# A change to a kernel

A Trainium2 kernel in raw Bass. Each change is traced through the code before it is run; then its result is given, and at the end why.

## The inputs

From the reference program:

~~~python
D_MODEL = 1024
BATCH = 1
SEQ = 512
DEPTH = 1
DEC_BATCH = 1
DEC_SEQ = 64
PAST_LEN = 512
CHUNK = 64
MIX_WIDTH = D_MODEL
R_WIDTH = MIX_WIDTH // 2
R_HEAD = 64
R_HEADS = R_WIDTH // R_HEAD
DECAY_LORA = 64
AAA_LORA = 64
GATE_LORA = 128
R_PROJ = 3 * R_WIDTH + DECAY_LORA + AAA_LORA + GATE_LORA
R_GN_EPS = R_HEAD * 1e-5
M_WIDTH = MIX_WIDTH - R_WIDTH
M_HEADDIM = 64
M_HEADS = M_WIDTH // M_HEADDIM
M_GROUPS = 2
M_STATE = 64
CONV_W = 4
CONV_DIM = M_WIDTH + 2 * M_GROUPS * M_STATE
M_PROJ = M_WIDTH + CONV_DIM + M_HEADS
IN_PROJ = R_PROJ + M_PROJ
N_KEYS = 128
N_EXPERTS = N_KEYS * N_KEYS
P_HEADS = 8
P_QDIM = 256
P_TOPK = 16
PEER_BLOCK = 256
NORM_EPS = 1e-6
kernel_name = 'hymba_rwkv7_mamba2_peer_stream_step'
~~~

The reference program's inputs, by name, type and shape:

~~~text
x_prompt: float32 [1, 512, 1024]
x_sample: float32 [1, 64, 1024]
state_rwkv_shift: float32 [1, 1, 1792]
state_rwkv_wkv: float32 [1, 1, 8, 64, 64]
state_mamba_conv: float32 [1, 1, 3, 768]
state_mamba_ssm: float32 [1, 1, 8, 64, 64]
norm1_w: float32 [1, 1024]
w_in: float32 [1, 1024, 3080]
rwkv_mu: float32 [1, 1792]
rwkv_w0: float32 [1, 512]
rwkv_w2: float32 [1, 64, 512]
rwkv_a0: float32 [1, 512]
rwkv_a2: float32 [1, 64, 512]
rwkv_g2: float32 [1, 128, 512]
rwkv_k_k: float32 [1, 512]
rwkv_k_a: float32 [1, 512]
rwkv_r_k: float32 [1, 8, 64]
rwkv_ln_w: float32 [1, 512]
rwkv_ln_b: float32 [1, 512]
mamba_conv_w: float32 [1, 4, 768]
mamba_conv_b: float32 [1, 768]
mamba_dt_bias: float32 [1, 8]
mamba_A_log: float32 [1, 8]
mamba_D: float32 [1, 8]
mamba_norm_w: float32 [1, 512]
w_out: float32 [1, 1024, 1024]
norm2_w: float32 [1, 1024]
peer_w_q: float32 [1, 1024, 2048]
peer_sub_keys: float32 [1, 2, 128, 128]
peer_u: float32 [1, 16384, 1024]
peer_v: float32 [1, 16384, 1024]
final_norm_w: float32 [1024]
~~~

## The kernel

This version passes the check below. Parts that the changes do not touch are left out, as marked.

~~~python
from contextlib import ExitStack
import numpy as np
import concourse.bass as bass
from concourse import mybir
F32 = mybir.dt.float32
F32R = mybir.dt.float32r
U32 = mybir.dt.uint32
ALU = mybir.AluOpType
ACT = mybir.ActivationFunctionType
AX_X = mybir.AxisListType.X
P = 128
D_MODEL = 1024
# ... lines 13 to 17 left out
R_WIDTH = 512
M_WIDTH = 512
HEADS = 8
HD = 64
# ... lines 22 to 82 left out
def bc(ap, axis, shape):
    return ap.unsqueeze(axis).broadcast_to(shape)
# ... lines 85 to 89 left out
    def __init__(self, core, ctx, name, x=None):
# ... lines 91 to 105 left out
    def sem(self, name):
        return self.ctx.enter_context(self.nc.semaphore(name))
# ... lines 108 to 111 left out
        self.sem, self.n = sem, 0
# ... lines 113 to 119 left out
class Gemm:
    def __init__(self, core, ctx, name, acts, count, dram, banks=(0, 1, 2, 3)):
        self.acts = acts
        self.core, self.count, self.dram, self.banks = core, count, dram, banks
# ... lines 124 to 135 left out
    def split_high(self, act, c):
# ... lines 137 to 139 left out
        act.activation(self.wh[:, c % 2, :], self.raw[:, c % 3, :], ACT.Copy).then_inc(self.high, 1)
# ... lines 141 to 144 left out
    def multiply(self, pe, c, ready=None):
# ... lines 146 to 151 left out
        for half, dt in order:
            if ready is not None and half == 0:
                pe.wait_ge(ready[0], ready[1] + dt + 1)
            cols, w = slice(half * HALF, (half + 1) * HALF), slice(dt * P, (dt + 1) * P)
# ... lines 156 to 160 left out
class Norm:
    def __init__(self, core, ctx, name, acts, which, halves, bank, sq=None):
        self.acts = acts
        self.core, self.which, self.halves, self.b = core, which, halves, bank
# ... lines 165 to 172 left out
        core, ctx, name = self.core, self.ctx, self.name
# ... lines 174 to 195 left out
    def act_high(self, act):
        for dt in range(DT):
            act.wait_ge(self.scaled, self.b9 + dt + 2)
            act.activation(self.acts.hi[:, dt, :], self.y[:, dt % 2, :], ACT.Copy).then_inc(self.high, 1)
    def dve(self, dve):
        dve.wait_ge(self.summed, self.b8 + DT)
        for half in range(2):
            cols = slice(half * HALF, (half + 1) * HALF)
# ... lines 204 to 231 left out
def project_in(core, following):
    nc, a = core.nc, core.a
    with ExitStack() as ctx:
# ... lines 235 to 263 left out
        with nc.Block() as block:
# ... lines 265 to 313 left out
            def _(act):
# ... lines 315 to 330 left out
                for c in range(NCT):
                    act.wait_ge(gemm.done, c + 1)
                    a0, a1 = gemm.out(c, 0), gemm.out(c, 1)
                    n1 = SEQ - HALF
                    if c < RT:
# ... lines 336 to 338 left out
                        act.activation(row[:, SEQ + 1:SEQ + 2], shift_in[:, c:c + 1], ACT.Copy)
                        act.activation(row[:, 1:1 + HALF], a0, ACT.Copy)
                        act.activation(row[:, 1 + HALF:1 + SEQ], a1[:, 0:n1], ACT.Copy)
                        act.activation(row[:, SEQ + 2:], a1[:, n1:], ACT.Copy).then_inc(gemm.taken, 1)
                    elif c < RT + XT_:
# ... lines 344 to 348 left out
                        act.activation(row[:, g + SEQ:g + SEQ + g], cst[:, x, :], ACT.Copy)
                        act.activation(row[:, g:g + HALF], a0, ACT.Copy)
                        act.activation(row[:, g + HALF:g + SEQ], a1[:, 0:n1], ACT.Copy)
                        act.activation(row[:, g + SEQ + g:], a1[:, n1:], ACT.Copy).then_inc(gemm.taken, 1)
                        if x >= 1:
                            silu(x - 1)
                    elif c < RT + XT_ + ZT:
# ... lines 356 to 359 left out
                        act.activation(out[:, c % 3, HALF:TOK], a1, ACT.Silu).then_inc(gemm.taken, 1)
                    else:
                        act.activation(dts[:, 0, 0:HALF], a0[0:8, :], ACT.Identity, bias=dtp[:, 0:1]).then_inc(dtc, 1)
                        act.activation(dts[:, 0, HALF:], a1[0:8, :], ACT.Identity, bias=dtp[:, 0:1]).then_inc(gemm.taken, 1)
                        act.wait_ge(gemm.taken, NCT)
                        link(act.activation(dts[:, 1, :], dts[:, 0, :], ACT.Abs))
                        link(act.activation(dts[:, 2, :], dts[:, 1, :], ACT.Exp, scale=-1.0))
# ... lines 367 to 370 left out
            def _(dve):
# ... lines 372 to 386 left out
                for x in range(XT_):
                    c = RT + x
                    dve.wait_ge(gemm.taken, c + 1)
                    row = px[:, x % 2, :]
                    dve.tensor_copy(conv_out[:, x, 0, :], row[:, SEQ:SEQ + CONV_W - 1]).then_inc(tails, 1)
                    link(dve.tensor_scalar(tmp[:, 0, :], row[:, 0:XWIN], cw[:, x, 0:1], None, ALU.mult))
                    if x >= 1:
                        dve.wait_ge(silued, x)
                    link(dve.scalar_tensor_tensor(out=tmp[:, 1, :], in0=row[:, 1:1 + XWIN], scalar=cw[:, x, 1:2],
                                                  in1=tmp[:, 0, :], op0=ALU.mult, op1=ALU.add))
                    link(dve.scalar_tensor_tensor(out=tmp[:, 0, :], in0=row[:, 2:2 + XWIN], scalar=cw[:, x, 2:3],
                                                  in1=tmp[:, 1, :], op0=ALU.mult, op1=ALU.add))
                    dve.scalar_tensor_tensor(out=tmp[:, 1, :], in0=row[:, 3:3 + XWIN], scalar=cw[:, x, 3:4],
                                             in1=tmp[:, 0, :], op0=ALU.mult, op1=ALU.add).then_inc(conved, 1)
                    dve.wait_ge(conved, x + 1)
                    dve.tensor_copy(conv_out[:, x, 1, :], row[:, XWIN:XWIN + CONV_W - 1]).then_inc(mixed, 1)
                dve.wait_ge(mixed, RT + XT_)
                dve.wait_ge(dtc, 2)
                link(dve.tensor_scalar(dts[:, 0, :], dts[:, 0, :], 0.0, None, ALU.max))
# ... lines 406 to 416 stand in the diff
                j = i + {"A": 1, "Y": 0, "S": 0, "C": -1}[name[0]]
                if 0 <= j < NT:
                    parts.append((name, j))
        parts.append(("B5", i))
    return parts + [(f"C{n}", NT - 1) for n in range(1, 5)]
def last_level(i):
    return LEVELS if TILES[i][1] == P else LEVELS - 1
def mixer_jobs():
    jobs = []
    for part, i in tile_parts():
        one = {
            "A1": [("k", "act"), ("w", "dve"), ("a", "dve"), ("r", "act"), ("v", "act"), ("g", "act"),
                   ("mb", "act"), ("mx", "act"), ("mz", "act")],
            "A2": [("cinc", "act"), ("cexc", "act"), ("dec", "act"), ("cs", "dve"), ("cb0", "dve"), ("cb1", "dve")],
            "A4": [("cst0", "dve"), ("cst1", "dve")],
            "B1": [("bT", "act"), ("kT", "act"), ("aT", "act"), ("rT", "act")]
                  + [(f"{name}{e}", "dve") for name in ("ab", "m") for e in range(2)]
                  + [(f"al{e}", "act") for e in range(2) if TILES[i][1] == P],
            "S1": [("ak0", "dve"), ("ak1", "dve")],
            "S2": [("rb0", "dve"), ("rb1", "dve")],
            "S3": [("rk0", "act"), ("rk1", "act")],
            "B5": [("y", "act"), ("om", "act"), ("u", "act"), ("o", "act"), ("s", "dve")],
            "C4": [("or", "act")],
        }.get(part, [])
        if part[0] == "L":
# ... lines 442 to 444 left out
            one += {1: [("yo0", "dve"), ("yo1", "dve")], 2: [("yd", "dve")], 3: [("st", "dve")]}.get(n, [])
        jobs += [(name, i, taker) for name, taker in one]
    return jobs
class Banks:
    def __init__(self, core, jobs):
        self.core = core
        self.done = core.sem("banks_done")
        self.taken = {"act": core.sem("banks_taken_act"), "dve": core.sem("banks_taken_dve")}
        self.number, self.order, count = {}, [], {"act": 0, "dve": 0}
        for n, (name, i, taker) in enumerate(jobs):
            count[taker] += 1
            self.number[name, i] = n
            self.order.append((self.taken[taker], count[taker]))
# ... lines 458 to 470 left out
    def wait_taken(self, eng, name, i):
        eng.wait_ge(*self.order[self.number[name, i]])
def mix(core, params, om):
    nc, a = core.nc, core.a
    with ExitStack() as ctx:
# ... lines 476 to 480 left out
        wa = sb("wa_sigmoid", P, 2, R_WIDTH)
        einc, eneg, eexc = (sb(n, P, HEADS, HD) for n in ("e_inc", "e_neg", "e_exc"))
        dec2 = sb("decay_cols", P, 2, 4, 2)
        kk, km = sb("kk", P, HEADS, HD), sb("k_mod", P, HEADS, HD)
        bh2, kh2 = (sb(n, P, 2, R_WIDTH) for n in ("b_hat", "k_hat"))
        ah, rh = (sb(n, P, R_WIDTH) for n in ("a_hat", "r_hat"))
        bT, kT, aT, rT = (sb(n, P, 4, P) for n in ("b_hatT", "k_hatT", "a_hatT", "r_hatT"))
# ... lines 488 to 492 left out
        s0d = sb("s_mid_pairs", P, 4, 2, HD)
        st = sb("wkv_states", P, 5, 4, HD)
        us = sb("u_sol", P, HEADS, HD)
        os_ = sb("o_tok", P, HEADS, HD)
        t0, t1, t4 = (sb(n, P, HEADS, HD) for n in ("tmp_a", "bonus_prod", "bonus_v"))
        ys = t0
# ... lines 499 to 510 left out
        ym, t2 = sb("y_mamba", P, HEADS, HD), sb("tmp_c", P, HEADS, HD)
        t5 = sb("state_tmp", P, 4, HD)
        msmall = sb("msmall", P, 4, HEADS)
        pm_in, xbc_in = sb("pm_in", P, 2, RT, P), sb("xbc_in", P, 2, XT_, P)
        z_in, dt_in = sb("z_in", P, 2, ZT, P), sb("dt_in", 8, 2, 2, P)
        b = Banks(core, mixer_jobs())
        rows_in = [core.sem(f"tile_rows_in{n}") for n in range(2)]
        inner = core.sem("inner_acts")
        par_in = params.loaded
        zeroed = core.sem("states_zeroed")
        tanhs = core.sem("wa_sigmoids")
        states = core.sem("states_ready")
        hats = core.sem("hats")
        mt_rdy = core.sem("mT_ready")
        x_rdy, xt_rdy = core.sem("inv_first"), core.sem("invT_first")
        s0d_rdy = core.sem("s_mid_pairs_ready")
        exps = core.sem("exps_ready")
        dab_rdy = core.sem("dA_rows_ready")
        seg_exp = core.sem("segments_exp")
        l_rdy = core.sem("weights_ready")
        cse = core.sem("cs_exps")
# ... lines 532 to 537 stand in the diff
        bonus_sum = core.sem("bonus_summed")
        ksq = core.sem("key_squared")
        skip = core.sem("skip_ready")
        ysq = core.sem("mamba_squared")
        om_rdy, or_rdy = core.sem("mamba_out_ready"), core.sem("rwkv_out_ready")
        bonus, bonus_v = core.sem("bonus_products"), core.sem("bonus_times_v")
        yinv, ginv = core.sem("mamba_inverse_root"), core.sem("group_inverse_root")
        stored = core.sem("states_stored")
        into = [1, 0, 1, 2, 4]
        frm = [0, 1, 0, 1, 3]
        def b_over(eng, i):
            b.wait_taken(eng, "s", i)
            b.wait_taken(eng, "om", i)
            eng.wait_ge(states, i + 1)
            eng.wait_ge(bonus_v, i + 1)
        def a_over(eng, i):
            eng.wait_ge(hats, 4 * (i + 1))
            eng.wait_ge(l_rdy, 2 * (i + 1))
            eng.wait_ge(xdt_rdy, 2 * (i + 1))
            eng.wait_ge(bonus_sum, i + 1)
# ... lines 558 to 564 left out
        def b_fence(eng, i):
            if i:
                b_over(eng, i - 1)
        def run_parts(parts):
            for part, i in tile_parts():
                if part in parts:
                    parts[part](i, *TILES[i])
        def scale_outputs(eng, link, i, T):
# ... lines 573 to 576 left out
            link(eng.tensor_tensor(o, o, bc(small_b[0:T, 6, :], 2, [T, HEADS, HD]), ALU.mult))
# ... lines 578 to 581 left out
        with nc.Block() as block:
            @block.sync
            def _(sp):
# ... lines 585 to 592 left out
                sp.dma_start(st[:, 3, :, :], a["wkv_in"]).then_inc(par_in, 16)
# ... lines 594 to 599 left out
                sp.dma_start(a["wkv_out"][:, 0], st[:, 2, :, :]).then_inc(stored, 16)
                sp.dma_start(a["ssm_out"][:, 0], ht[:, 2, :, :]).then_inc(stored, 16)
                sp.dma_start(a["wkv_out"][:, 1], st[:, 4, :, :]).then_inc(stored, 16)
# ... lines 603 to 605 left out
            def _(pe):
# ... lines 607 to 622 left out
                def a1(i, tok, T, rc, xc):
# ... lines 624 to 641 left out
                def a2(i, tok, T, rc, xc):
# ... lines 643 to 645 left out
                    for name, m in (("cinc", C_DINC), ("cexc", C_DEXC)):
                        o = b.start(pe, name, i)
                        b.finish(pe.matmul(o[0:T, :], cst[0:T, m:m + T], wa[0:T, 0, :], start=True, stop=True))
                    o = b.start(pe, "dec", i)
                    for n in range(4):
                        ins = pe.matmul(o[:, 2 * n:2 * n + 2], wa[0:T, 0, n * P:(n + 1) * P],
# ... lines 652 to 659 left out
                    for g in range(2):
                        o = b.start(pe, f"cb{g}", i)
                        gs = slice(g * HD, (g + 1) * HD)
                        b.finish(pe.matmul(o[0:T, 0:T], xbi[gs, 4], xbi[gs, 5], start=True, stop=True))
                def a4(i, tok, T, rc, xc):
# ... lines 665 to 667 left out
                def scores(name, i, T, lhs, rhs):
                    o = [b.start(pe, f"{name}{e}", i) for e in range(2)]
                    for q in range(4):
                        for e in range(2):
                            es = slice(e * HD, (e + 1) * HD)
                            ins = pe.matmul(o[e][0:T, q * T:(q + 1) * T], lhs[es, q, 0:T], rhs[es, q, 0:T],
                                            start=True, stop=True)
                            if q == 3:
                                b.finish(ins)
                def blocks(name, i, T, lhs, rhs):
                    o = [b.start(pe, f"{name}{e}", i) for e in range(2)]
                    for q in range(4):
                        for e in range(2):
                            es = slice(e * HD, (e + 1) * HD)
                            for d in range(T // HALF_T):
                                ds = slice(d * HALF_T, (d + 1) * HALF_T)
                                ins = pe.matmul(o[e][ds, q * HALF_T:(q + 1) * HALF_T], lhs[es, q, ds], rhs[es, q, ds],
                                                start=True, stop=True)
                            if q == 3:
                                b.finish(ins)
                def by_block(o, T, lhs, rhs, at=0):
                    for q in range(4):
                        for d in range(T // HALF_T):
                            ds = slice(d * HALF_T, (d + 1) * HALF_T)
                            ins = pe.matmul(o[ds, at + q * HALF_T:at + (q + 1) * HALF_T], lhs[ds, q, :], rhs[ds, q, :],
# ... lines 693 to 699 stand in the diff
                        for q in range(4):
                            ins = pe.transpose(o[:, q * T:(q + 1) * T], src[0:T, q * P:(q + 1) * P], ident[0:T, 0:T])
                        b.finish(ins)
                    b.wait_taken(pe, "aT", i)
                    blocks("ab", i, T, bT, aT)
                    blocks("m", i, T, aT, bT)
                    if T == P:
                        lo, hi = slice(0, HALF_T), slice(HALF_T, P)
                        o = [b.start(pe, f"al{e}", i) for e in range(2)]
                        for q in range(4):
                            for e in range(2):
                                es = slice(e * HD, (e + 1) * HD)
                                ins = pe.matmul(o[e][lo, q * HALF_T:(q + 1) * HALF_T], bT[es, q, lo], aT[es, q, hi],
                                                start=True, stop=True)
                                if q == 3:
                                    b.finish(ins)
# ... lines 716 to 724 stand in the diff
                        xbi = xbc_in[:, i % 2, :, 0:T]
                        for e in range(2):
                            if n == 1:
                                pe.wait_ge(x_rdy, 2 * i + e + 1)
                                pe.wait_ge(xt_rdy, 2 * i + e + 1)
                            else:
                                b.wait_taken(pe, f"x{n - 1}{e}", i)
                            b.finish(by_block(b.start(pe, f"q{n}{e}", i), T, mT[:, e], inv[:, e, 0]))
                        for e in range(2):
                            b.wait_taken(pe, f"q{n}{e}", i)
                            o = b.start(pe, f"x{n}{e}", i)
                            by_block(o, T, inv[:, e, 1], pq[:, e])
                            b.finish(by_block(o, T, pq[:, e], inv[:, e, 1], 4 * HALF_T))
                        if n == 1:
                            if i not in (0, 4):
                                b.wait_taken(pe, "st", i - 1)
                            for g in range(2):
                                gs = slice(g * HD, (g + 1) * HD)
                                o = b.start(pe, f"yo{g}", i)
                                b.finish(pe.matmul(o[0:T, 0:4 * HD], xbi[gs, 5], ht[gs, frm[i], :, :],
# ... lines 745 to 753 left out
                        if n == 3:
                            o = b.start(pe, "st", i)
                            for g in range(2):
                                gs = slice(g * HD, (g + 1) * HD)
# ... lines 758 to 761 left out
                def join(i, tok, T, rc, xc):
                    lo, hi = slice(0, HALF_T), slice(HALF_T, P)
# ... lines 764 to 775 left out
                def b5(i, tok, T, rc, xc):
                    vt, bh, kh = vt2[:, i % 2], bh2[:, i % 2], kh2[:, i % 2]
                    last = last_level(i)
                    pe.wait_ge(s0d_rdy, 2 * (i + 1))
                    cols = [slice(h * HD, (h + 1) * HD) for h in range(HEADS)]
                    def pair_state(o, lhs, q, first):
                        pe.matmul(o[0:T, q * P:(q + 1) * P], lhs[:, q, 0:T],
                                  s0d[:, q].rearrange("p e d -> p (e d)"), start=first, stop=False,
# ... lines 784 to 803 left out
                    outs("om", i, T, ym)
# ... lines 805 to 807 left out
                    for q in range(4):
                        pair_state(o, rT, q, q == 0)
# ... lines 810 to 835 left out
                run_parts({"A1": a1, "A2": a2, "A4": a4, "B1": b1, "S1": s1, "S2": s2, "S3": s3, "B5": b5, "C4": c4,
                           **{f"L{n}": level(n) for n in range(1, LEVELS)}, f"L{LEVELS}": join})
            @block.scalar
            def _(act):
                act.wait_ge(par_in, 7 * 16)
                def take(name, i, dst, cols, func=ACT.Copy, **kw):
# ... lines 842 to 845 left out
                def a1(i, tok, T, rc, xc):
# ... lines 847 to 853 left out
                    for n in range(2):
                        b.wait_taken(act, ("w", "a")[n], i)
                        act.activation(wa[0:T, n, :], wa[0:T, n, :], ACT.Sigmoid).then_inc(tanhs, 1)
                    take("r", i, rt[0:T], 512)
                    take("v", i, vt[0:T], 512)
                    take("g", i, gt[0:T], 512)
                    take("mb", i, mbt[0:T, :], P + 16)
                    take("mx", i, mxt[0:T], 512)
                    take("mz", i, mzt[0:T], 512)
                def a2(i, tok, T, rc, xc):
                    o = b.get(act, "cinc", i)
                    o3 = o[0:T, :].rearrange("p (h d) -> p h d", d=HD)
                    act.activation(eneg[0:T], o3, ACT.Exp, scale=-1.0).then_inc(exps, 1)
                    b.took(act.activation(einc[0:T], o3, ACT.Exp), "cinc", i)
                    take("cexc", i, eexc[0:T], 512, ACT.Exp)
                    take("dec", i, dec2[:, i % 2, :, :], 8, ACT.Exp)
                    b.wait_taken(act, "cs", i)
                    act.activation(ecs2[0:T, i % 2], csv[0:T], ACT.Exp).then_inc(cse, 1)
                    act.activation(hdec2[0:HD, i % 2, :], msmall[0:HD, 0, 0:4], ACT.Exp).then_inc(cse, 1)
                    act.activation(hdec2[HD:P, i % 2, :], msmall[HD:P, 0, 4:8], ACT.Exp).then_inc(cse, 1)
                    act.wait_ge(knorm_in, i + 1)
                    act.activation(small[0:T, 1, :], small[0:T, 0, :], ACT.Sqrt).then_inc(knorm, 1)
                def a4(i, tok, T, rc, xc):
                    for g in range(2):
                        b.wait_taken(act, f"cst{g}", i)
# ... lines 879 to 885 stand in the diff
                        if T == P:
                            take(f"al{e}", i, mL[:, e], 4 * HALF_T)
                def s3(i, tok, T, rc, xc):
                    for e in range(2):
                        take(f"rk{e}", i, rk[0:T, e, :, 0:T], 4 * T)
                def last_blocks(name, i, e, T):
                    o = b.get(act, name, i)[:, :].rearrange("p (x q t) -> p x q t", x=2, t=HALF_T)
                    if T == P:
                        act.activation(inv[0:HALF_T, e, 0], o[0:HALF_T, 0], ACT.Copy)
                    for d in range(T // HALF_T):
                        ds = slice(d * HALF_T, (d + 1) * HALF_T)
                        ins = act.activation(xt[ds, e, :, ds], o[ds, 1], ACT.Copy)
                    b.took(ins, name, i)
                def join(i, tok, T, rc, xc):
                    lo, hi = slice(0, HALF_T), slice(HALF_T, P)
                    for name, out, dst in ((f"q{LEVELS}", hi, pq[hi]), (f"x{LEVELS}", lo, xt[lo, :, :, hi])):
                        for e in range(2):
                            o = b.get(act, f"{name}{e}", i)[out, 0:4 * HALF_T].rearrange("p (q t) -> p q t", t=HALF_T)
                            b.took(act.activation(dst[:, e], o, ACT.Copy), f"{name}{e}", i)
                def level(n):
                    def run(i, tok, T, rc, xc):
                        for e in range(2):
                            if n < LEVELS - 1:
                                take(f"x{n}{e}", i, inv[0:T, e].rearrange("p x q t -> p (x q t)"), 8 * HALF_T)
                            else:
                                last_blocks(f"x{n}{e}", i, e, T)
# ... lines 912 to 917 stand in the diff
                        act.wait_ge(hats, 4 * (i + 1) + 2)
                    take("y", i, ys[0:T], 512)
                    take("om", i, om[:, 4:8, tok:tok + T], 4 * T)
                    take("u", i, us[0:T], 512)
                    take("o", i, os_[0:T], 512)
                def c2(i, tok, T, rc, xc):
                    act.wait_ge(gnorm_in, i + 1)
                    act.activation(small_b[0:T, 5, :], small_b[0:T, 4, :], ACT.Sqrt).then_inc(gnorm, 1)
                def c4(i, tok, T, rc, xc):
                    take("or", i, om[:, 0:4, tok:tok + T], 4 * T)
                run_parts({"A1": a1, "A2": a2, "A4": a4, "B1": b1, "S3": s3, "B5": b5, "C2": c2, "C4": c4,
                           **{f"L{n}": level(n) for n in range(1, LEVELS)}, f"L{LEVELS}": join})
            @block.gpsimd
            def _(pool):
                pool.memset(st[:, 0, :, :], 0.0).then_inc(zeroed, 1)
                pool.memset(ht[:, 0, :, :], 0.0).then_inc(zeroed, 1)
                pool.memset(s0d[:], 0.0).then_inc(zeroed, 1)
                pool.memset(xt[:], 0.0).then_inc(zeroed, 1)
                pool.wait_ge(par_in, 7 * 16)
                link = core.chains["pool"].on(pool)
                TT = pool.tensor_tensor
                def row(n, T):
                    return rows[0:T, n, :].rearrange("p (h d) -> p h d", d=HD)
                def per_head(ap, T):
                    return bc(ap, 2, [T, HEADS, HD])
                def a1(i, tok, T, rc, xc):
                    a_fence(pool, i)
                    b.wait_taken(pool, "k", i)
                    link(TT(kk[0:T], kt[0:T], row(2, T), ALU.mult))
                    TT(t0[0:T], kk[0:T], kk[0:T], ALU.mult).then_inc(ksq, 1)
                def a2(i, tok, T, rc, xc):
                    b.wait_taken(pool, "mb", i)
                    pool.tensor_copy(dab[0:T, :, 0:T], bc(mbt2[0:T, i % 2, P + 8:P + 16], 2, [T, HEADS, T])).then_inc(dab_rdy, 1)
                    b.wait_taken(pool, "mx", i)
                    TT(xdt2[0:T, i % 2], mxt2[0:T, i % 2], per_head(mbt2[0:T, i % 2, P:P + 8], T), ALU.mult).then_inc(xdt_rdy, 1)
                def a3(i, tok, T, rc, xc):
                    pool.wait_ge(kmod, i + 1)
                    b.wait_taken(pool, "r", i)
                    link(TT(t1[0:T], rt[0:T], km[0:T], ALU.mult))
                    TT(t1[0:T], t1[0:T], row(4, T), ALU.mult).then_inc(bonus, 1)
                    pool.wait_ge(cse, 3 * (i + 1))
# ... lines 959 to 965 stand in the diff
                        TT(x, x, bc(cst[0:T, C_IDB:C_IDB + HALF_T], 1, [T, 4, HALF_T]), ALU.add).then_inc(x_rdy, 1)
                def s3(i, tok, T, rc, xc):
                    for e in range(2):
                        b.wait_taken(pool, f"rk{e}", i)
                        x = rk[0:T, e, :, 0:T]
                        TT(x, x, bc(cst[0:T, C_TRI:C_TRI + T], 1, [T, 4, T]), ALU.mult).then_inc(rk_rdy, 1)
                def l1(i, tok, T, rc, xc):
                    TT(t2[0:T], mxt2[0:T, i % 2], per_head(heads_row[0:T, :], T), ALU.mult).then_inc(skip, 1)
                def y2(i, tok, T, rc, xc):
                    b.wait_taken(pool, "yd", i)
                    b.wait_taken(pool, "mz", i)
                    pool.wait_ge(skip, i + 1)
                    link(TT(ym[0:T], ym[0:T], t2[0:T], ALU.add))
# ... lines 979 to 987 stand in the diff
                        pool.wait_ge(or_rdy, i)
                    pool.wait_ge(bonus_sum, i + 1)
                    TT(t4[0:T], vt2[0:T, i % 2], per_head(bonus2[0:T, i % 2, :], T), ALU.mult).then_inc(bonus_v, 1)
                def c3(i, tok, T, rc, xc):
                    if i < NT - 1:
                        scale_outputs(pool, link, i, T)
                run_parts({"A1": a1, "A2": a2, "A3": a3, "B1": b1, "S3": s3, "L1": l1, "Y2": y2, "L5": l5, "B5": b5, "C3": c3})
            @block.vector
            def _(dve):
                link = core.chains["dve"].on(dve)
                dve.wait_ge(par_in, 7 * 16)
                dve.wait_ge(zeroed, 4)
                TT, STT, TS = dve.tensor_tensor, dve.scalar_tensor_tensor, dve.tensor_scalar
                def row(n, T):
                    return rows[0:T, n, :].rearrange("p (h d) -> p h d", d=HD)
                def h3(ap):
                    return ap.rearrange("p (h d) -> p h d", d=HD)
                def per_head(ap, T):
                    return bc(ap, 2, [T, HEADS, HD])
                def mask4(c, T):
                    return bc(cst[0:T, c:c + T], 1, [T, 4, T])
                def block_mask(c, T):
                    return bc(cst[0:T, c:c + HALF_T], 1, [T, 4, HALF_T])
                def in_blocks(name, i, T, dst, mask):
                    o = b.get(dve, name, i)[0:T, 0:4 * HALF_T].rearrange("p (q t) -> p q t", t=HALF_T)
                    b.took(TT(dst, o, block_mask(mask, T), ALU.mult), name, i)
                def q4(o, T):
                    return o[0:T, 0:4 * T].rearrange("p (q t) -> p q t", t=T)
                def a1(i, tok, T, rc, xc):
                    a_fence(dve, i)
                    for n, name in enumerate(("w", "a")):
                        o = b.get(dve, name, i)[0:T, :]
                        b.took(TT(wa[0:T, n, :], o, rows[0:T, n, :], ALU.add), name, i)
                def a2(i, tok, T, rc, xc):
                    dve.wait_ge(ksq, i + 1)
                    dve.tensor_reduce(small[0:T, 0, :], t0[0:T], AX_X, ALU.add).then_inc(knorm_in, 1)
                    dve.wait_ge(tanhs, 2 * (i + 1))
                    dve.wait_ge(knorm_in, i + 1)
                    b.wait_taken(dve, "k", i)
                    link(STT(out=t0[0:T], in0=h3(wa[0:T, 1, :]), scalar=1.0, in1=row(3, T), op0=ALU.subtract, op1=ALU.mult))
                    STT(out=km[0:T], in0=t0[0:T], scalar=1.0, in1=kt[0:T], op0=ALU.add, op1=ALU.mult).then_inc(kmod, 1)
                    dve.wait_ge(kmod, i + 1)
                def a2b(i, tok, T, rc, xc):
                    o = b.get(dve, "cs", i)
                    dve.tensor_copy(csv[0:T], o[0:T, 0:16].rearrange("p (a h) -> p a h", h=HEADS))
                    b.took(dve.tensor_copy(msmall[:, 0, :], o[:, 16:24]), "cs", i)
                    for g in range(2):
                        o = b.get(dve, f"cb{g}", i)
                        b.took(TT(cb[0:T, g, 0:T], o[0:T, 0:T], cst[0:T, C_TRI:C_TRI + T], ALU.mult), f"cb{g}", i)
                def a3(i, tok, T, rc, xc):
                    dve.wait_ge(knorm, i + 1)
# ... lines 1039 to 1045 stand in the diff
                def a4(i, tok, T, rc, xc):
                    b.wait_taken(dve, "cs", i)
                    for g in range(2):
                        o = b.get(dve, f"cst{g}", i)
                        for h in range(4):
                            ins = TS(seg2[0:T, i % 2, 4 * g + h, 0:T], o[0:T, h * T:(h + 1) * T],
                                     csv[0:T, 0, 4 * g + h:4 * g + h + 1], 0.0, ALU.subtract, ALU.min)
                        b.took(ins, f"cst{g}", i)
                    dve.wait_ge(bonus, i + 1)
                    dve.tensor_reduce(bonus2[0:T, i % 2, :], t1[0:T], AX_X, ALU.add).then_inc(bonus_sum, 1)
                def a5(i, tok, T, rc, xc):
                    b.wait_taken(dve, "dec", i)
                    b.wait_taken(dve, "r", i)
                    if i:
                        b.wait_taken(dve, "rT", i - 1)
                    STT(out=h3(ah[0:T, :]), in0=kk[0:T], scalar=-1.0, in1=eexc[0:T], op0=ALU.mult, op1=ALU.mult).then_inc(hats, 1)
                    TT(h3(rh[0:T, :]), rt[0:T], einc[0:T], ALU.mult).then_inc(hats, 1)
                    for g in range(2):
                        dve.wait_ge(seg_exp, 2 * i + g + 1)
                        b.wait_taken(dve, f"cb{g}", i)
                        sg = seg2[0:T, i % 2, 4 * g:4 * g + 4, 0:T]
                        TT(sg, sg, bc(cb[0:T, g, 0:T], 1, [T, 4, T]), ALU.mult).then_inc(l_rdy, 1)
# ... lines 1068 to 1077 stand in the diff
                    b.wait_taken(dve, "ab1", i)
# ... lines 1079 to 1084 stand in the diff
                        b.took(TT(dst[0:T, e, :, 0:T], o, mask4(mask, T), ALU.mult), f"{name}{e}", i)
                def s1(i, tok, T, rc, xc):
                    masked("ak", i, T, ak, C_MS)
                def s2(i, tok, T, rc, xc):
                    masked("rb", i, T, rb, C_TRI)
                def level(n):
                    def run(i, tok, T, rc, xc):
                        for e in range(2):
                            in_blocks(f"q{n}{e}", i, T, pq[0:T, e], C_LEV + n * HALF_T)
                        if n == 4:
                            dve.wait_ge(ysq, i + 1)
                            link(dve.tensor_reduce(msmall[0:T, 1, 0:2],
                                                   t2[0:T].rearrange("p (g h) d -> p g (h d)", g=2), AX_X, ALU.add))
                            TS(msmall[0:T, 2, 0:2], msmall[0:T, 1, 0:2], 1.0 / 256, NORM_EPS, ALU.mult,
                               ALU.add).then_inc(mnorm_in, 1)
                        if n == 5:
                            dve.wait_ge(mnorm, i + 1)
                            dve.reciprocal(msmall[0:T, 1, 0:2], msmall[0:T, 3, 0:2]).then_inc(yinv, 1)
                    return run
                def y1(i, tok, T, rc, xc):
                    for g in range(2):
                        o = b.get(dve, f"yo{g}", i)[0:T, 0:4 * HD]
                        b.took(TT(ym[0:T, 4 * g:4 * g + 4, :], h3(o),
                                  bc(ecs2[0:T, i % 2, 0, 4 * g:4 * g + 4], 2, [T, 4, HD]), ALU.mult), f"yo{g}", i)
                def y2(i, tok, T, rc, xc):
                    o = b.get(dve, "yd", i)[0:T, :]
                    b.wait_taken(dve, "yo1", i)
                    b.took(TT(ym[0:T], h3(o), ym[0:T], ALU.add), "yd", i)
                def y3(i, tok, T, rc, xc):
                    link(TT(t5[:], ht[:, frm[i]], bc(hdec2[:, i % 2, :], 2, [P, 4, HD]), ALU.mult))
                    o = b.get(dve, "st", i)[:, 0:4 * HD]
                    b.took(TT(ht[:, into[i]], h3(o), t5[:], ALU.add), "st", i)
                    b.wait_taken(dve, "st", i)
                def b5(i, tok, T, rc, xc):
                    o = b.get(dve, "s", i)[:, 0:4 * HD]
                    dve.wait_ge(s0d_rdy, 2 * (i + 1))
                    for e in range(2):
                        es = slice(e * HD, (e + 1) * HD)
                        ins = TT(t5[es], h3(o[es]), s0d[es, :, e, :], ALU.add)
                    b.took(ins, "s", i)
                    b.wait_taken(dve, "s", i)
                    TT(st[:, into[i]], t5[:], bc(dec2[:, i % 2, :, 1], 2, [P, 4, HD]), ALU.mult).then_inc(states, 1)
                def c1(i, tok, T, rc, xc):
                    b.wait_taken(dve, "o", i)
                    if i:
                        dve.wait_ge(or_rdy, i)
                    link(dve.tensor_reduce(small_b[0:T, 0, :], os_[0:T], AX_X, ALU.add))
                    link(TS(small_b[0:T, 1, :], small_b[0:T, 0, :], 1.0 / HD, None, ALU.mult))
                    link(TT(os_[0:T], os_[0:T], per_head(small_b[0:T, 1, :], T), ALU.subtract))
                    link(TT(t1[0:T], os_[0:T], os_[0:T], ALU.mult))
                    link(dve.tensor_reduce(small_b[0:T, 2, :], t1[0:T], AX_X, ALU.add))
                    TS(small_b[0:T, 4, :], small_b[0:T, 2, :], 1.0 / HD, GN_EPS, ALU.mult, ALU.add).then_inc(gnorm_in, 1)
                def c3(i, tok, T, rc, xc):
                    dve.wait_ge(gnorm, i + 1)
# ... lines 1139 to 1145 stand in the diff
    with ExitStack() as ctx:
        gemm = Gemm(core, ctx, "wout", acts, DT, a["w_out"])
        om = acts.x
        x_in = [core.sem(f"res_in{n}") for n in range(4)]
        high, low, added = core.sem("o_high"), core.sem("o_low"), core.sem("res_added")
        with nc.Block() as block:
            @block.sync
            def _(sp):
                gemm.load(sp, 0)
                gemm.load(sp, 1)
                gemm.load(sp, 2)
                for n in range(4):
                    sp.wait_ge(low, 2 * n + 2)
                    sp.dma_start(acts.x[:, 2 * n:2 * n + 2, :], a["x"][:, 2 * n:2 * n + 2]).then_inc(x_in[n], 16)
                for c in range(3, DT):
                    gemm.load(sp, c)
                for c in range(3):
                    following.load(sp, c)
            @block.gpsimd
# ... lines 1165 to 1175 left out
            def _(act):
                for dt in range(DT):
                    if dt == 2:
                        gemm.split_high(act, 0)
                    act.activation(acts.hi[:, dt, :], om[:, dt, :], ACT.Copy).then_inc(high, 1)
# ... lines 1181 to 1199 left out
def route_jobs(nq):
    jobs, h = [], 0
    for c in range(nq):
        for _ in range(4 if c == 4 else 2 if c > 4 else 0):
            jobs.append(("hidden", h))
            h += 1
        jobs.append(("q", c))
    return jobs + [("hidden", n) for n in range(h, AHEAD4)]
def route(core, norm, gemm, jobs, sel, numbers):
    nc, a = core.nc, core.a
    with ExitStack() as ctx:
# ... lines 1211 to 1242 left out
        with nc.Block() as block:
# ... lines 1244 to 1263 left out
            def _(pool):
                pool.memset(sc[:, :, NT - 1, :], 0.0).then_inc(zeroed, 1)
                def match_keys(h, side):
                    pool.wait_ge(matched, 2 * h + side + 1)
                    e4 = match[:, side].rearrange("p n (a b) -> p n a b", a=TOPK)
                    pool.tensor_tensor(e4, e4, bc(idf[:, h % 2, side], 2, [P, NT, TOPK, TOPK]), ALU.mult).then_inc(keyed, 1)
# ... lines 1270 to 1298 left out
            def _(act):
                def take_scores(c):
# ... lines 1301 to 1305 left out
                    act.activation(sc[:, c % 2, 0:4, :], bank.rearrange("p (n k) -> p n k", n=4), ACT.Copy)
                    bank = core.bank(5 + 2 * (c % 2))
                    act.activation(sc[0:DEC_SEQ, c % 2, 4, :], bank[0:DEC_SEQ, 0:P], ACT.Copy).then_inc(s_taken, 1)
# ... lines 1309 to 1313 left out
                for j, (kind, n) in enumerate(jobs):
# ... lines 1315 to 1317 left out
                    if kind == "q":
                        if n >= 2:
                            act.wait_ge(s_done, n - 1)
                        act.activation(qT[:, n % 2, 0:HALF], gemm.out(j, 0), ACT.Copy)
                        act.activation(qT[:, n % 2, HALF:], gemm.out(j, 1), ACT.Copy).then_inc(gemm.taken, 1)
# ... lines 1323 to 1331 left out
                for n, (tok, T, _, _) in enumerate(TILES):
                    act.wait_ge(turned, n + 1)
                    act.activation(sel[:, :, tok:tok + T],
                                   core.psum[:, 4 + n % 2, 0:3 * P].rearrange("p (k t) -> p k t", k=3)[:, :, 0:T],
                                   ACT.Copy).then_inc(sel_out, 1)
            @block.vector
            def _(dve):
# ... lines 1339 to 1357 left out
                def finish_picks(h):
                    hs = slice(h * TOPK, (h + 1) * TOPK)
# ... lines 1360 to 1371 left out
                for h in range(P_HEADS):
# ... lines 1373 to 1381 left out
                    link(dve.tensor_tensor(c4, bc(val[:, 0], 3, grid), bc(val[:, 1], 2, grid), ALU.add))
# ... lines 1383 to 1387 left out
                    for side in range(2):
                        dve.tensor_tensor(match[:, side].rearrange("p n (a b) -> p n a b", a=TOPK), bc(rkf[:, side], 3, grid),
# ... lines 1390 to 1396 left out
class U:
# ... lines 1398 to 1407 left out
    def split_high(self, act, g, jj):
        act.wait_ge(self.loaded[jj // 2], g * 16 + 16)
        act.activation(self.hi[:, jj % 2], self.raw[:, jj // 2, jj % 2], ACT.Copy).then_inc(self.high, 1)
# ... lines 1411 to 1414 left out
def spread_gates(core, acts, u, sel, iota):
    nc, a = core.nc, core.a
    with ExitStack() as ctx:
# ... lines 1418 to 1445 left out
        with nc.Block() as block:
# ... lines 1447 to 1488 left out
            def _(pe):
                pe.sem_inc(hid_done, 4)
                with pe.Fori(0, steps) as it:
                    for g in range(PER):
# ... lines 1493 to 1499 left out
                        if g in AFTER:
# ... lines 1501 to 1503 left out
                            cols = slice(half * HALF, (half + 1) * HALF)
                            for dt in range(DT):
                                w = slice(dt * P, (dt + 1) * P)
# ... lines 1507 to 1510 left out
            def _(act):
                def gate(it, g):
                    act.wait_ge(onehots, it * PER + g + 1)
                    for t in range(ACT_T):
                        o = pair[:, g % SLOTS, FOUR + t, :]
                        ins = act.activation(o, o, ACT.Copy, scale=curg[:, g, t:t + 1])
# ... lines 1517 to 1523 left out
                with act.Fori(0, steps) as it:
                    for g in range(LEAD):
                        gate(it, g)
                    for g in range(PER):
# ... lines 1528 to 1534 left out
                        act.activation(stage[:, b, :, r * FOUR:(r + 1) * FOUR, :], src, ACT.Copy).then_inc(staged, 1)
                        if g in SPLIT:
# ... lines 1537 to 1539 left out
                            act.activation(uh[:, s], u.raw[:, s, 0], ACT.Copy).then_inc(u_high, 1)
# ... lines 1541 to 1551 left out
            def _(dve):
                dve.sem_inc(lasts, 1)
                dve.sem_inc(bank_done, SLOTS)
                with dve.Fori(0, steps) as it:
# ... lines 1556 to 1564 left out
                    for g in range(PER):
                        dve.wait_ge(bank_done, it * PER + g + 1)
                        n = FOUR + ACT_T
                        dve.tensor_tensor(pair[:, g % SLOTS, 0:n, :], bc(iota[:, :], 1, [P, n, N_KEYS]),
                                          bc(cur[:, g].rearrange("p a t -> p (a t)")[:, 0:n], 2, [P, n, N_KEYS]),
# ... lines 1570 to 1572 left out
def experts(core, acts, u, following):
    nc, a = core.nc, core.a
    with ExitStack() as ctx:
# ... lines 1576 to 1597 left out
        def groups(whole, loaded, before=None, after=None, align=None):
# ... lines 1599 to 1642 left out
        def split_v_high(act, g, q):
            act.wait_ge(v_in[q], g * 16 + 16)
            act.wait_ge(out_done, g * OUTS + 4 * q + 4 + OUTS)
            act.activation(vh[:, q], v_raw[:, q], ACT.Copy).then_inc(v_high, 1)
# ... lines 1647 to 1649 left out
        def hidden(pe, g):
            for jj in range(JJ):
# ... lines 1652 to 1654 left out
                for half in range(2):
                    o = core.psum[:, 2 * (jj % 2) + half, 0:HALF]
                    cols = slice(half * HALF, (half + 1) * HALF)
                    for dt in range(DT):
                        w = slice(dt * P, (dt + 1) * P)
# ... lines 1660 to 1662 left out
        def out(pe, g, par):
            for k in range(OUTS):
# ... lines 1665 to 1669 left out
                for jj in range(JJ):
                    if k == 0:
                        pe.wait_ge(w_low, g * JJ + jj + 1 + 2)
                    w = slice(jj * QW + dt % 2 * P, jj * QW + dt % 2 * P + P)
                    cols = slice(half * HALF, (half + 1) * HALF)
# ... lines 1675 to 1683 left out
        def gated_high(act, g, par, jj):
# ... lines 1685 to 1687 left out
            act.activation(wh[:, par, jj, :], prod[:, jj % 2, :], ACT.Copy).then_inc(w_high, 1)
# ... lines 1689 to 1791 left out
        core = Core(nc, ctx, a)
# ... lines 1793 to 1880 left out
~~~

## The check

Each version is built for the chip and then run in the instruction-level simulator with its race detector on. The run must end, and the outputs must be finite and agree with the reference within bounds. A version can fail by a data race, a semaphore race, a deadlock, NaN or inf, wrong values, a read of memory that it has not written, or a refusal by the build. The simulator fills memory that was never written with NaN and refuses most reads of bytes that still belong to an earlier tile.

## Change 1, to the kernel above

~~~diff
--- before.py
+++ after.py
@@ -406,11 +406,11 @@
                 link(dve.tensor_tensor(dto[:, 0, :], dts[:, 0, :], dts[:, 1, :], ALU.add))
                 dve.tensor_scalar(dto[:, 1, :], dto[:, 0, :], dtp[:, 2:3], -1.0, ALU.mult, ALU.mult).then_inc(dtv, 1)
 def tile_parts():
-    parts = [(name, 0) for name in ("A1", "A2", "A2b", "A3", "A4", "A5")]
-    between = {1: ("C1", "Y1", "S1", "A1"), 2: ("C2", "A2", "Y2", "A2b", "S2"), 3: ("C3", "A3", "Y3", "S3"),
-               4: ("A4", "C4"), 5: ("A5",)}
+    parts = [(name, 0) for name in ("A1", "A2", "A2b", "A3", "A4", "A3b", "A5")]
+    between = {1: ("C1", "Y1", "S1", "A1"), 2: ("C2", "A2", "Y2", "A2b", "S2"), 3: ("C3", "A3", "Y3"),
+               4: ("A4", "C4", "A3b"), 5: ("A5",)}
     for i in range(NT):
-        parts.append(("B1", i))
+        parts += [("B1", i), ("S3", i)]
         for n in range(1, last_level(i) + 1):
             parts.append((f"L{n}", i))
             for name in between.get(n, ()):
@@ -532,6 +532,8 @@
         xdt_rdy = core.sem("xdt_ready")
         rk_rdy = core.sem("rkT_ready")
         kmod = core.sem("k_mod_ready")
+        kscaled = core.sem("k_scaled")
+        yscaled = core.sem("mamba_scaled")
         knorm_in, knorm = core.sem("key_norm_arg"), core.sem("key_norm")
         mnorm_in, mnorm = core.sem("mamba_norm_arg"), core.sem("mamba_norm")
         gnorm_in, gnorm = core.sem("group_norm_arg"), core.sem("group_norm")
@@ -693,7 +695,6 @@
                                             start=True, stop=True)
                     return ins
                 def b1(i, tok, T, rc, xc):
-                    b_fence(pe, i)
                     for n, (name, src) in enumerate((("bT", bh2[:, i % 2]), ("kT", kh2[:, i % 2]), ("aT", ah), ("rT", rh))):
                         pe.wait_ge(hats, 4 * i + n + 1)
                         o = b.start(pe, name, i)
@@ -716,9 +717,9 @@
                 def s1(i, tok, T, rc, xc):
                     scores("ak", i, T, kT, aT)
                 def s2(i, tok, T, rc, xc):
-                    b.wait_taken(pe, "rT", i)
                     scores("rb", i, T, bT, rT)
                 def s3(i, tok, T, rc, xc):
+                    b.wait_taken(pe, "rT", i)
                     scores("rk", i, T, kT, rT)
                 def level(n):
                     def run(i, tok, T, rc, xc):
@@ -879,7 +880,6 @@
                         sg = seg2[0:T, i % 2, 4 * g:4 * g + 4, 0:T]
                         act.activation(sg, sg, ACT.Exp).then_inc(seg_exp, 1)
                 def b1(i, tok, T, rc, xc):
-                    b_fence(act, i)
                     for name, dst in (("bT", bT), ("kT", kT), ("aT", aT), ("rT", rT)):
                         take(name, i, dst[:, :, 0:T], 4 * T)
                     for e in range(2):
@@ -912,6 +912,11 @@
                         if n == 4:
                             act.wait_ge(mnorm_in, i + 1)
                             act.activation(msmall[0:T, 3, 0:2], msmall[0:T, 2, 0:2], ACT.Sqrt).then_inc(mnorm, 1)
+                        if n == 5:
+                            act.wait_ge(yinv, i + 1)
+                            for g in range(2):
+                                y = ym[0:T, 4 * g:4 * g + 4, :]
+                                act.activation(y, y, ACT.Copy, scale=msmall[0:T, 1, g:g + 1]).then_inc(yscaled, 1)
                     return run
                 def b5(i, tok, T, rc, xc):
                     if i + 1 < NT:
@@ -959,7 +964,6 @@
                     pool.wait_ge(xdt_rdy, 2 * i + 1)
                     TT(xw2[0:T, i % 2], xdt2[0:T, i % 2], per_head(ecs2[0:T, i % 2, 1, :], T), ALU.mult).then_inc(xdt_rdy, 1)
                 def b1(i, tok, T, rc, xc):
-                    b_fence(pool, i)
                     for e in range(2):
                         b.wait_taken(pool, f"m{e}", i)
                         x = inv[0:T, e, 0]
@@ -979,9 +983,7 @@
                     link(TT(ym[0:T], ym[0:T], mzt2[0:T, i % 2], ALU.mult))
                     TT(t2[0:T], ym[0:T], ym[0:T], ALU.mult).then_inc(ysq, 1)
                 def l5(i, tok, T, rc, xc):
-                    pool.wait_ge(yinv, i + 1)
-                    yg = ym[0:T].rearrange("p (g h) d -> p g (h d)", g=2)
-                    link(TT(yg, yg, bc(msmall[0:T, 1, 0:2], 2, [T, 2, 4 * HD]), ALU.mult))
+                    pool.wait_ge(yscaled, 2 * (i + 1))
                     TT(ym[0:T], ym[0:T], row(7, T), ALU.mult).then_inc(om_rdy, 1)
                 def b5(i, tok, T, rc, xc):
                     if i:
@@ -1039,7 +1041,9 @@
                     link(TS(small[0:T, 2, :], small[0:T, 1, :], 1e-12, None, ALU.max))
                     link(dve.reciprocal(small[0:T, 3, :], small[0:T, 2, :]))
                     link(TT(kk[0:T], kk[0:T], per_head(small[0:T, 3, :], T), ALU.mult))
-                    link(TT(t0[0:T], kk[0:T], h3(wa[0:T, 1, :]), ALU.mult))
+                    TT(t0[0:T], kk[0:T], h3(wa[0:T, 1, :]), ALU.mult).then_inc(kscaled, 1)
+                def a3b(i, tok, T, rc, xc):
+                    dve.wait_ge(kscaled, i + 1)
                     b.wait_taken(dve, "cinc", i)
                     TT(h3(bh2[0:T, i % 2, :]), t0[0:T], eneg[0:T], ALU.mult).then_inc(hats, 1)
                     TT(h3(kh2[0:T, i % 2, :]), km[0:T], eneg[0:T], ALU.mult).then_inc(hats, 1)
@@ -1068,10 +1072,6 @@
                 def b1(i, tok, T, rc, xc):
                     b_fence(dve, i)
                     for e in range(2):
-                        es = slice(e * HD, (e + 1) * HD)
-                        TT(s0d[es, :, e, :], st[es, frm[i]], bc(dec2[es, i % 2, :, 0], 2, [HD, 4, HD]),
-                           ALU.mult).then_inc(s0d_rdy, 1)
-                    for e in range(2):
                         in_blocks(f"ab{e}", i, T, mT[0:T, e], C_MSB)
                     for e in range(2):
                         in_blocks(f"m{e}", i, T, inv[0:T, e, 0], C_LEV)
@@ -1079,6 +1079,10 @@
                     for e in range(2):
                         link(TT(mT[0:T, e], mT[0:T, e], block_mask(C_IDB, T), ALU.add))
                         TT(inv[0:T, e, 1], mT[0:T, e], block_mask(C_LTB, T), ALU.mult).then_inc(xt_rdy, 1)
+                    for e in range(2):
+                        es = slice(e * HD, (e + 1) * HD)
+                        TT(s0d[es, :, e, :], st[es, frm[i]], bc(dec2[es, i % 2, :, 0], 2, [HD, 4, HD]),
+                           ALU.mult).then_inc(s0d_rdy, 1)
                 def masked(name, i, T, dst, mask):
                     for e in range(2):
                         o = q4(b.get(dve, f"{name}{e}", i), T)
@@ -1139,7 +1143,7 @@
                     dve.reciprocal(small_b[0:T, 6, :], small_b[0:T, 5, :]).then_inc(ginv, 1)
                     if i == NT - 1:
                         scale_outputs(dve, link, i, T)
-                run_parts({"A1": a1, "A2": a2, "A2b": a2b, "A3": a3, "A4": a4, "A5": a5, "Y1": y1, "Y2": y2, "Y3": y3, "B1": b1, "S1": s1, "S2": s2, "B5": b5, "C1": c1, "C3": c3,
+                run_parts({"A1": a1, "A2": a2, "A2b": a2b, "A3": a3, "A3b": a3b, "A4": a4, "A5": a5, "Y1": y1, "Y2": y2, "Y3": y3, "B1": b1, "S1": s1, "S2": s2, "B5": b5, "C1": c1, "C3": c3,
                            **{f"L{n}": level(n) for n in range(1, LEVELS)}})
 def project_out(core, acts, norm, following):
     nc, a = core.nc, core.a
~~~

### Trace

1. Hunks in order.
- `tile_parts`: S3 moves from level 3 to directly after B1. A3b is added after A4 in the first list, and after C4 at level 4.
- Semaphores `kscaled` and `yscaled` are new.
- PE `b1`, ACT `b1` and Pool `b1` lose `b_fence`; DVE keeps it.
- PE: `b.wait_taken(pe, "rT", i)` moves from `s2` to `s3`.
- ACT level 5: two in-place Copies scale `ym[0:T, 4g:4g+4, :]` by `msmall[0:T, 1, g:g+1]`, each raising `yscaled`.
- Pool `l5`: its multiply goes, and it waits for `yscaled` at 2(i+1).
- DVE `a3` ends at `t0`, raising `kscaled`; `a3b` writes `bh2` and `kh2`.
- DVE `b1`: the `s0d` writes move from first to last.
- The DVE part table gains "A3b".

2. Parts and job order. In "A3b" the first letter is A, so j = i+1, and tile 0 is in the first list. Does every consumer see the same bank order? `mixer_jobs` and every engine's `run_parts` iterate `tile_parts`. For T=128 the sequence is bT, kT, aT, rT, ab0, ab1, m0, m1, al0, al1, rk0, rk1, q10, q11. PE starts them in that order. ACT takes bT..rT, al0, al1, rk0, rk1 in that order, and DVE takes ab0, ab1, m0, m1. Each taker's count in `Banks` agrees with its program. For T=64 the al jobs are absent in both places.

3. The removed fence carried four waits: "s" taken, "om" taken, `states`, and `bonus_v`, all for tile i-1. Which accesses before the next cross-engine wait depended on them?
- PE in B1 and S3 writes only PSUM, through `b.start`. It reads `bh2`, `kh2`, `ah`, `rh` after `pe.wait_ge(hats, 4 * i + n + 1)`, and the transposed tensors after taken counts.
- ACT writes `bT`, `kT`, `aT`, `rT`, `mL` and now `rk`.
- Pool first waits for m0 taken.

4. Can ACT overwrite `rT` at i=1 while PE still reads tile 0's? In B5(0) ACT takes y, om, u, o, then enters B1(1). Its first `take("bT", 1, ...)` needs PE's bT matmuls done, which PE issues after all of B5(0), job "s" included. The Trainium skill's TensorE page states that MATMULs start and complete in program order, so the done count for bT(1) covers all PE reads of tile 0's `rT`. The same reasoning holds for `mL`. Tile 4 after tile 3 behaves alike.

5. `rk`: ACT's rk take now comes before level 1. Tile i-1's `rk` was masked by Pool (`rk_rdy`) and read by PE in B5(i-1). The PE wait on `rk_rdy` is in left-out lines that the change does not touch. ACT's write follows the done count of rk0(i), later than those reads. Pool masks after `b.wait_taken(pool, f"rk{e}", i)`. On PE, `s3` waits for rT taken, and `s2` follows at level 2, so its `rT` use is covered by the earlier wait.

6. Double-buffered memory is subtler. Pool's `b5(i-1)` reads `vt2[:, (i-1) % 2]` for `bonus_v`, and ACT's A1(i+1) writes the same half; the removed ACT fence held `bonus_v` for i-1. Part of the A fence is left out. The printed lines suffice: A1(i+1) follows L1(i), where ACT takes x10 and x11. PE's x10 follows `b.wait_taken(pe, f"q{n}{e}", i)`, taken by DVE after its `b1(i)`, which still begins with `b_fence(dve, i)`. ACT therefore inherits all four waits before A1. Pool inherits them through m0 taken, PE through `xt_rdy`.

7. Could removing fences create a cycle? DVE's fence at i waits for om from ACT, bonus_v from Pool B5(i-1), and its own counts; all of these precede B1(i) in program order on their engines. PE running ahead stalls at `b.start` or at DVE's takes, and DVE needs nothing from PE beyond B5(i-1) to pass the fence. No cycle forms there.

8. `s0d` moved. It reads `st[es, frm[i]]` after the fence's `states` wait of i, and overwrites `s0d` after om and s of tile i-1 were taken, s being PE's last B5 job. `s0d_rdy` still reaches 2(i+1), awaited by PE and DVE in B5. At i=0 DVE waited for `zeroed` at 4 and for `par_in`. Levels and S1 read no `s0d` in the printed lines.

9. `t0` now lives from A3(i+1) across A4(i+1) to A3b(i+1), and `ys = t0`. Can ACT's "y" take land between? ACT's `b5(i)` waits `act.wait_ge(hats, 4 * (i + 1) + 2)`, reached only by the kh2 write, which follows the last `t0` read. Could `scale_outputs` write `t0`? Part of it is left out; Pool's C3 there had no printed order against DVE's `t0` operations in A3 beforehand, so nothing printed makes it a user. Pool's next `t0` write is A1(i+2), one tile later.

10. `a3b` waits `kscaled` at i+1: a same-engine read-after-write needs a semaphore, and this supplies it. `eneg` is ordered by cinc taken, the later of ACT's two exponentials; `km` was already waited through `kmod`. Hats still rise in the order bh2, kh2, ah, rh, because A3b precedes A5 in both lists. DVE's A4 before it waits for cst from PE and `bonus` from Pool's A3, neither of which waits for hats in printed lines; PE's opening A4 lines are left out. `bh2[(i+1)%2]` was last read by job s(i-1), which DVE took.

11. ACT scaling of `ym`. Is Pool's `ym` write complete? Pool raises `ysq` after the linked `ym` product; DVE at level 4 waits `ysq`, raises `mnorm_in`; ACT raises `mnorm`; DVE at level 5 waits it and raises `yinv`; ACT waits `yinv` at i+1. `msmall` row 1 is the reciprocal, covered by the same count. Columns 4g..4g+3 with scalar g equal the removed `(g h)` broadcast, so the values match. A [T,1] scale and an SBUF operand are legal; `ACT.Copy, scale=curg[...]` already has the form.

12. Cycle at level 5? ACT first takes x5, which needs q5 taken by DVE; DVE then waits only for `mnorm`, raised by ACT at level 4, and raises `yinv`. Pool's l5 waits `yscaled` at 2, 4, ..., 10, then raises `om_rdy`, needed only in B5. Last tile: levels run to 5 if LEVELS is 6, as the part tables suggest, so the Copies run there too.

13. Later reuse: `msmall` row 1 is rewritten at level 4 of i+1, and `ym` at its Y1. DVE's fence waits om(i) taken, which follows `om_rdy`, which follows `yscaled`. Both Copies precede those writes.

14. Weighing. Two more semaphores are the only resource growth, and the full count cannot be formed from printed lines. The riskiest new access is ACT's in-place write of `ym`, closed by `act.wait_ge(yinv, i + 1)` ahead of it and `pool.wait_ge(yscaled, 2 * (i + 1))` after; the removed fences are closed through DVE's remaining `b_fence` and PE order. No fault was found, so the forecast is a pass, with residual doubt in left-out lines.

Verdict before the run: it passes the check (chance of passing: 89 in 100).

### Result

The version passed the check. It also gave the right result on a Trainium2 chip.

## Why change 1 passed

A near version failed with a data race:

~~~text
RaceCondition: Single-core race (core 0)
READ(r_hatT) without proper synchronization with prior op WRITE(r_hatT) which is Activation instruction #389, but this READ is only synchronized with Activation instructions through #388.
Prior Instruction I-5298 : ACT Activation wait:S[banks_done]>=288 out=[dt.float32@r_hatT_set:[[512, 128], [128, 4], [1, 64]]] in=[dt.float32@banks_set+3584:[[4096, 128], [1, 256]], 0, 1, 0] func=ActivationFunctionType.Copy  update:S[banks_taken_act]++1
[cut]
~~~

From that version to this one:

~~~diff
--- before.py
+++ after.py
@@ -718,7 +718,7 @@
                     scores("ak", i, T, kT, aT)
                 def s2(i, tok, T, rc, xc):
-                    b.wait_taken(pe, "rT", i)
                     scores("rb", i, T, bT, rT)
                 def s3(i, tok, T, rc, xc):
+                    b.wait_taken(pe, "rT", i)
                     scores("rk", i, T, kT, rT)
                 def level(n):
~~~

It holds because `s3` now opens with `b.wait_taken(pe, "rT", i)`. `S3` runs directly after `B1`, so `scores("rk", i, T, kT, rT)` is PE's first reader of `rT`, and `s2` follows at level 2.

The near version left that wait in `s2`. Its message names a READ of `r_hatT` against ACT write #389, with PE synchronized only through #388. The wait in `b1`, `b.wait_taken(pe, "aT", i)`, covers aT, the take just before rT, which fits #388. That the reader is the `rk` matmul is likely; the message prints only the write.

The write covers 64 columns, so T is 64, and it reads `banks_set+3584`, which is bank 7 (7 × 512). Likely the full tiles were ordered by bank reuse: if jobs rotate over eight banks, `rk1` falls on rT's bank, and `scores` starts both banks before its first matmul. Without the `al` jobs it falls on kT's bank. The allocator's lines are left out.

In the kernel before the change, `S3` stood at level 3, after `s2` and its wait.

The rule is in the code and the message: the first cross-engine reader must be synchronized through the take, by a wait for it or for later work that covers it.

The trace in hindsight. The forecast was right. Step 5 decided it: rT is awaited in `s3`, and `s2` comes later. Step 14 ranked the `ym` scaling as riskiest; the near run broke on `rT`, which step 5 had closed.

Recounted: `yscaled` ends at 10 for five tiles, and `hats` at 4(i+1)+2 is the kh2 write.

Steps that lean on left-out lines include 5 (PE's `rk_rdy` wait), 9 (`scale_outputs`), 10 (PE's A4 opening, and the last reader of `bh2`), 12 and 13 (where PE awaits `om_rdy`). Step 12 infers LEVELS from the part tables. The pass settles these doubts for the simulator's check, and the separate chip run gave the right result.

To carry over. When a part that reads a buffer written by another engine is moved ahead of the part holding the wait, check that the wait moves to the new first reader, and trace the short tile too, since omitted jobs may remove ordering that bank reuse gave.
